# A change to a kernel

A Trainium2 kernel in Tile. Each change is traced through the code before it is run; then its result is given, and at the end why.

## The inputs

From the reference program:

~~~python
D_MODEL = 1024
BATCH = 1
SEQ = 256
DEPTH = 2
HEAD_DIM = 64
BLOCK = 128
A_GROUPS = ((128, 1), (512, 4), (2048, 16))
A_HEADS = 12
A_W = A_HEADS * HEAD_DIM
B_Q_HEADS = 16
B_KV_HEADS = 2
B_WINDOW = 128
B_QW = B_Q_HEADS * HEAD_DIM
B_KVW = B_KV_HEADS * HEAD_DIM
C_HEADS = 8
C_KEY_DIM = 64
C_VAL_DIM = 128
C_CHUNK = 128
C_QK = C_HEADS * C_KEY_DIM
C_V = C_HEADS * C_VAL_DIM
N_BRANCH = 3
D_FF = 2816
ROPE_THETA = 10000.0
LN_EPS = 1e-5
ALPHA = (2.0 * DEPTH) ** 0.25
BETA = (8.0 * DEPTH) ** -0.25
IN_SPLITS = (A_W, A_W, A_W, A_W, A_W, A_W, A_W, A_W, A_W, B_QW, B_KVW, B_KVW, C_QK, C_QK, C_V, C_V, N_BRANCH * D_MODEL)
V_COLS = (2, 5, 8, 11, 14)
IN_COLS = sum(IN_SPLITS)
kernel_name = 'hybrid_dilated_swa_retention_macaron_deepnorm'
_drawn_inputs = setup_inputs
def setup_inputs(seed: int = 0) -> dict:
    key = jax.random.key(seed)
    ks = jax.random.split(key, 20)
    f32 = jnp.float32
    def nrm(k, shape, scale):
        return jax.random.normal(k, shape, f32) * scale
    x = jax.random.normal(ks[0], (BATCH, SEQ, D_MODEL), f32)
    offsets = jax.random.randint(ks[1], (BATCH, 1), 0, 4096, dtype=jnp.int32)
    positions = (jnp.arange(SEQ, dtype=jnp.int32)[None, :] + offsets).astype(jnp.int32)
    col_scale = jnp.concatenate([jnp.full((n,), BETA if i in V_COLS else 1.0, f32) for i, n in enumerate(IN_SPLITS)])
    w_in = nrm(ks[2], (DEPTH, D_MODEL, IN_COLS), D_MODEL ** -0.5) * col_scale
    gate_bias = nrm(ks[3], (DEPTH, N_BRANCH * D_MODEL), 0.02)
    attn_sinks = nrm(ks[4], (DEPTH, B_Q_HEADS), 0.5)
    w_proj_a = nrm(ks[5], (DEPTH, A_W, D_MODEL), BETA * A_W ** -0.5)
    w_proj_b = nrm(ks[6], (DEPTH, B_QW, D_MODEL), BETA * B_QW ** -0.5)
    w_proj_c = nrm(ks[7], (DEPTH, C_V, D_MODEL), BETA * C_V ** -0.5)
    w_out = nrm(ks[8], (DEPTH, D_MODEL, D_MODEL), BETA * D_MODEL ** -0.5)
    ffn1_up = nrm(ks[9], (DEPTH, D_MODEL, 2 * D_FF), D_MODEL ** -0.5)
    ffn1_down = nrm(ks[10], (DEPTH, D_FF, D_MODEL), BETA * D_FF ** -0.5)
    ffn2_up = nrm(ks[11], (DEPTH, D_MODEL, 2 * D_FF), D_MODEL ** -0.5)
    ffn2_down = nrm(ks[12], (DEPTH, D_FF, D_MODEL), BETA * D_FF ** -0.5)
    ln1_g = 1.0 + nrm(ks[13], (DEPTH, D_MODEL), 0.02)
    ln1_b = nrm(ks[14], (DEPTH, D_MODEL), 0.02)
    ln2_g = 1.0 + nrm(ks[15], (DEPTH, D_MODEL), 0.02)
    ln2_b = nrm(ks[16], (DEPTH, D_MODEL), 0.02)
    ln3_g = 1.0 + nrm(ks[17], (DEPTH, D_MODEL), 0.02)
    ln3_b = nrm(ks[18], (DEPTH, D_MODEL), 0.02)
    return {'x': x, 'positions': positions, 'w_in': w_in, 'gate_bias': gate_bias, 'attn_sinks': attn_sinks,
            'w_proj_a': w_proj_a, 'w_proj_b': w_proj_b, 'w_proj_c': w_proj_c, 'w_out': w_out,
            'ffn1_up': ffn1_up, 'ffn1_down': ffn1_down, 'ffn2_up': ffn2_up, 'ffn2_down': ffn2_down,
            'ln1_g': ln1_g, 'ln1_b': ln1_b, 'ln2_g': ln2_g, 'ln2_b': ln2_b, 'ln3_g': ln3_g, 'ln3_b': ln3_b}
def setup_inputs(seed=0):
    import zlib
    import numpy as np
    out = dict(_drawn_inputs(seed))
    spreads = {}
    factors = {'gate_bias': 64.0, 'attn_sinks': 25.19, 'w_proj_a': 4.295, 'w_proj_b': 4.003}
    for name, (base, spread) in spreads.items():
        noise = np.random.default_rng([zlib.crc32(name.encode()), seed]).standard_normal(out[name].shape)
        drawn = base * np.exp(spread * noise) if base else spread * noise
        out[name] = __import__('jax').numpy.asarray(drawn.astype(out[name].dtype))
    for name, factor in factors.items():
        out[name] = (out[name] * factor).astype(out[name].dtype)
    return out
~~~

## The kernel

This version passes the check below. Parts that the changes do not touch are left out, as marked.

~~~python
import math
from collections import deque
from contextlib import ExitStack
import numpy as np
import concourse.bass as bass
import concourse.tile as tile
from concourse import mybir
F32 = mybir.dt.float32
F32R = mybir.dt.float32r
BF16 = mybir.dt.bfloat16
I32 = mybir.dt.int32
AF = mybir.ActivationFunctionType
OP = mybir.AluOpType
PS = bass.MemoryType.PSUM
S, D, DEPTH, DFF = 256, 1024, 2, 2816
NA, HB, HC = 12, 16, 8
ALPHA = float(np.float32((2.0 * DEPTH) ** 0.25))
EPS = float(np.float32(1e-5))
NEG = -1e30
AW = 768
OFF_QB = 9 * AW
OFF_KB = OFF_QB + 1024
OFF_CQ = OFF_KB + 256
OFF_CK = OFF_CQ + 512
OFF_CV = OFF_CK + 512
OFF_CG = OFF_CV + 1024
OFF_G = OFF_CG + 1024
NEAR_ORDER = np.concatenate([np.arange(r, 128, 4) for r in range(4)])
HEAD_ORDER = np.array([16 * (n // 32) + n % 16 + 32 * (n % 32 // 16) for n in range(64)])
SWAP = [i ^ 16 for i in range(32)]
def up_cols(j):
    return np.concatenate([np.arange(256 * j, 256 * j + 256), DFF + np.arange(256 * j, 256 * j + 256)])
def a_cols(part, s):
    return part * AW + 256 * s + np.arange(256)
def roped(cols):
    return cols.reshape(-1, 64)[:, HEAD_ORDER].reshape(-1)
def mixer_chunks():
    out = []
    for n in range(2):
        out.append(("cv", n, OFF_CV + 512 * n + np.arange(512)))
    out.append(("cq", 0, roped(OFF_CQ + np.arange(512))))
    out.append(("ck", 0, roped(OFF_CK + np.arange(512))))
    for n in range(2):
        out.append(("bq", n, roped(OFF_QB + 512 * n + np.arange(512))))
    aqk = lambda s, g: out.append(("aqk", (s, g), np.concatenate([roped(a_cols(3 * g, s)), roped(a_cols(3 * g + 1, s))])))
    out.append(("bkv", 0, np.concatenate([roped(OFF_KB + np.arange(128)), OFF_KB + 128 + np.arange(128), a_cols(2, 0)])))
    for n in range(2):
        out.append(("cg", n, OFF_CG + 512 * n + np.arange(512)))
    for s in range(3):
        for g in range(3):
            aqk(s, g)
        if s == 1:
            out.append(("av0", 0, np.concatenate([a_cols(2, 1), a_cols(2, 2)])))
        out.append(("avf", s, np.concatenate([a_cols(5, s), a_cols(8, s)])))
    return out
def k_groups(kt):
    r = kt % 4
    return ([(0, r)] if r else []) + [(k, 4) for k in range(r, kt, 4)]
def plan():
    out = []
    std = lambda n: 512 * n + np.arange(512)
    def ffn(w):
        for j in range(11):
            out.append((w + "_up", "up", j, up_cols(j), 8))
        for n in range(2):
            out.append((w + "_down", "down", n, std(n), 22))
    ffn("ffn1")
    for kind, arg, cols in mixer_chunks():
        out.append(("w_in", kind, arg, cols, 8))
    gate = lambda b, n: out.append(("w_in", "gate", (b, n), OFF_G + 1024 * b + std(n), 8))
    proj = lambda b, n, w, kt: out.append((w, "proj", (b, n), std(n), kt))
    for n in range(2):
        proj(1, n, "w_proj_b", 8)
    for n in range(2):
        gate(1, n)
    for b, w, kt in ((2, "w_proj_c", 8), (0, "w_proj_a", 6)):
        for n in range(2):
            gate(b, n)
            proj(b, n, w, kt)
    for n in range(2):
# ... lines 81 to 83 left out
def unit_order():
    p = plan()
    units = [(c, k, n) for c, (_, _, _, _, kt) in enumerate(p) for k, n in k_groups(kt)]
    return p, units
def masks():
    i = np.arange(256)
    near = 128 + NEAR_ORDER[:, None] - i
    far = np.arange(128)[:, None] % 64 - i[:64]
    d = i[128:, None] - i
    ok = [(near >= 0) & (near <= 128), far >= 0, (far >= 0) & (far % 4 == 0), (d >= 0) & (d <= 127)]
    return np.ascontiguousarray(np.where(np.concatenate(ok, axis=1), 0.0, NEG).astype(np.float32))
def decay():
    f = np.float32
    h = np.arange(HC, dtype=f)
    lg = np.log1p(-np.exp2(f(-5.0) - h))
    i = np.arange(256, dtype=f)
    rel = i[None, :] - np.arange(128, dtype=f)[:, None]
    t = np.exp(lg[:, None, None] * np.maximum(rel, f(0.0)))
    t = np.where(rel >= 0, t, f(0.0)) * f(0.125)
    return np.ascontiguousarray(t.transpose(1, 0, 2)).astype(f)
class Kernel:
    PREP = 3
    STAGE = 3
    SLABS = 8
    def __init__(self, ctx, tc, a):
        self.tc, self.nc, self.a = tc, tc.nc, a
        self.ctx = ctx
        pool = lambda n, **k: ctx.enter_context(tc.tile_pool(name=n, **k))
        self.per = pool("per", bufs=1)
        self.wst = pool("wst", bufs=self.STAGE)
# ... lines 114 to 116 left out
        self.pt = pool("pt", bufs=1, space=PS)
        self.p1 = pool("p1", bufs=1, space=PS)
        self.tasks, self.fresh = [[], []], []
        self.pairs = []
        self.last = -3
        self.waiting = deque()
        self.now = 0
    def start(self, gen):
        self.fresh.append(gen)
    def queue(self, gen, kind):
        self.waiting.append((self.now + 2, gen, kind))
    def step(self, gens):
        alive = []
        for g in gens:
            try:
                next(g)
                alive.append(g)
            except StopIteration:
                pass
        return alive
    def tick(self, half):
        self.pairs = self.step(self.pairs)
        alive = self.step(self.tasks[half])
        kind = self.waiting and self.waiting[0][0] <= self.now and self.waiting[0][2]
        if kind and {"two": half == 1, "pair": self.now >= self.last + 4, "quad": not self.pairs}[kind]:
            g = self.waiting.popleft()[1]
            next(g)
            (alive if kind == "two" else self.pairs).append(g)
            self.last = self.now
        self.tasks[half] = alive + self.fresh
        self.fresh = []
        self.now += 1
    def busy(self):
        return self.waiting or self.fresh or self.pairs or self.tasks[0] or self.tasks[1]
    def drain(self):
        while self.busy():
            self.tick(0)
            self.tick(1)
    def build_units(self):
        self.chunks, self.units = [], []
        off = 0
        for l in range(DEPTH):
            p, us = unit_order()
            base = len(self.chunks)
            for c, (w, kind, arg, cols, kt) in enumerate(p):
                self.chunks.append(dict(layer=l, gemm=w, kind=kind, arg=arg, kt=kt, left=[0, 0], ps=[None, None],
                                        idx=c))
            for c, k, n in us:
                self.units.append((base + c, k, n, off))
                off += 128 * n * 512
        for c, k, n, _ in self.units:
# ... lines 168 to 172 left out
    def dma_until(self, u):
        while self.dma_next <= min(u, len(self.units) - 1):
            _, _, n, off = self.units[self.dma_next]
            t = self.wst.tile([128, 4, 512], F32, name="ws")
            w = self.a["w"]
            src = bass.AP(tensor=w.tensor, offset=w.offset + off, ap=[[n * 512, 128], [1, n * 512]])
            self.nc.sync.dma_start(t[:, :n].rearrange("p k n -> p (k n)"), src)
            self.staged[self.dma_next] = t
            self.dma_next += 1
    def dma_early(self, v, k):
        _, _, n, off = self.units[v]
        if k == 0:
            self.staged[v] = self.wst.tile([128, 4, 512], F32, name="ws")
            self.ready[v] = tuple(self.whl.tile([128, 4, 512], F32R, name=x) for x in ("wh", "wl"))
            self.dma_next = self.hi_next = self.lo_next = v + 1
        w = self.a["w"]
        self.nc.sync.dma_start(self.staged[v][:, k], bass.AP(tensor=w.tensor, offset=w.offset + off + 512 * k,
                                                             ap=[[n * 512, 128], [1, 512]]))
    def split_early(self, v, ks):
        for k in ks:
            self.split(*(x[:, k] for x in self.ready[v]), self.staged[v][:, k])
        if k == 3:
            self.dma_until(v + self.STAGE)
    def hi_until(self, u):
        while self.hi_next <= min(u, len(self.units) - 1):
            v = self.hi_next
            n = self.units[v][2]
            self.dma_until(v)
            wh = self.whl.tile([128, 4, 512], F32R, name="wh")
            wl = self.whl.tile([128, 4, 512], F32R, name="wl")
            self.ready[v] = (wh, wl)
            self.nc.scalar.activation(wh[:, :n], self.staged[v][:, :n], AF.Copy)
            self.hi_next += 1
    def lo_until(self, u):
        self.hi_until(u)
        while self.lo_next <= min(u, len(self.units) - 1):
            v = self.lo_next
            n = self.units[v][2]
            ws = self.staged.pop(v)
            wh, wl = self.ready[v]
            self.nc.vector.tensor_tensor(wl[:, :n], ws[:, :n], wh[:, :n].bitcast(F32), op=OP.subtract)
            self.lo_next += 1
            self.dma_until(v + self.STAGE)
    def mm_unit(self, u, t, mid=None, tick=False):
        nc = self.nc
        c, k0, n, _ = self.units[u]
        ch = self.chunks[c]
        if ch["ps"][t] is None:
            ch["ps"][t] = self.acc.tile([128, 512], F32, name="acc")
        ps = ch["ps"][t]
        wh, wl = self.ready[u]
        if k0 == 0 and t == 0:
            if ch["kind"] == "avf" and ch["arg"] == 2:
                assert self.b_done == 4
                self.queue_yT(1, 8)
            elif ch["kind"] == "gate" and ch["arg"] == (2, 0):
                self.queue_yT(2, 8)
            elif ch["kind"] == "gate" and ch["arg"] == (0, 0):
                self.drain()
                self.queue_yT(0, 6)
        ch["left"][t] -= 1
        parts = self.parts(ch, t)
        for i, (c0, c1, f) in enumerate(parts):
            for k in range(n):
                if mid and k == n // 2:
                    mid()
                pairs = f(k0 + k, wh[:, k], wl[:, k])
                for j, (a, b) in enumerate(pairs):
                    first = k0 + k == 0 and i == 0 and j == 0
                    last = ch["left"][t] == 0 and k == n - 1 and j == 2
                    nc.tensor.matmul(ps[:, c0:c1], a, b, start=first, stop=last, skip_group_check=len(parts) > 1)
        if tick:
            self.tick(t)
        if ch["left"][t] == 0:
            getattr(self, "done_" + ch["kind"])(ch, t, ps)
            ch["ps"][t] = None
    def parts(self, ch, t):
        kind = ch["kind"]
        def pairs(k):
            if kind == "down":
                return self.hT[0][:, k], self.hT[1][:, k]
            if kind in ("proj", "out"):
                hi, lo = (self.mT if kind == "out" else self.yT[ch["arg"][0]])[k // 4]
                return hi[:, k % 4], lo[:, k % 4]
            return self.xT[0][:, k], self.xT[1][:, k]
        def tokens(i, order, c0=0, c1=512):
            def f(k, wh, wl):
                h, l = (order(v, i) for v in pairs(k))
                return (l, wh[:, c0:c1]), (h, wl[:, c0:c1]), (h, wh[:, c0:c1])
            return f
        def channels(b):
            def f(k, wh, wl):
                h, l = pairs(k)
                c = slice(128 * b, 128 * b + 128)
                return (wl[:, c], h), (wh[:, c], l), (wh[:, c], h)
            return f
        nat = lambda v, i: v[:, 128 * i:128 * i + 128]
        if kind in ("cq", "ck", "bq", "aqk", "gate", "proj") or kind == "up" and ch["arg"] > 1 or kind == "bkv" and t == 0:
# ... lines 271 to 274 left out
    def setup(self):
        nc, a = self.nc, self.a
        self.x = [self.per.tile([128, 1024], F32, name=f"x{t}") for t in range(2)]
        self.ident = self.per.tile([128, 128], F32, name="ident")
# ... lines 279 to 292 left out
        self.xT = [self.per.tile([128, 8, 256], F32R, name=f"xT{i}") for i in range(2)]
        self.mask = self.per.tile([128, 640], F32, name="mask")
        self.sink = self.per.tile([128, DEPTH, HB], F32, name="sink")
        self.nhalf = self.per.tile([128, 4], F32, name="nhalf")
        nc.vector.memset(self.nhalf, -0.5)
        self.cos = self.per.tile([128, 256], F32, name="cos")
        self.sin = self.per.tile([128, 256], F32, name="sin")
        self.gbias = self.per.tile([128, DEPTH, 3, 8], F32, name="gbias")
        self.st = [self.per.tile([128, 2, 6], F32, name=f"st{t}") for t in range(2)]
    def warm_up(self, n):
        if n == 6:
            self.zero = self.fp.tile([128, 512], BF16, name="zero")
            self.nc.vector.memset(self.zero, 0.0)
            self.warm = self.p1.tile([128, 512], F32, name="S", bufs=2)
        for _ in range(n):
            self.nc.tensor.matmul(self.warm, self.zero[:, :128], self.zero, start=True, stop=True)
    def late_setup(self):
        nc, a, p = self.nc, self.a, self.fp
        sk, ps = a["attn_sinks"], a["pos"]
        pos = p.tile([128, 256], I32, name="pos")
        freq = p.tile([128, 2], F32, name="freq")
# ... lines 314 to 323 left out
        ang = p.tile([128, 256], F32, name="ang")
        n = p.tile([128, 256], F32, name="n")
# ... lines 326 to 341 left out
        nc.scalar.activation(self.sin, ang, AF.Sin, scale=freq[:, 1:2])
# ... lines 343 to 348 left out
    def load_gain(self, queue, which, l, tiles):
        self.g, self.b = tiles
        for t, n in ((self.g, "g"), (self.b, "b")):
            v = self.a[f"ln{which}_{n}"]
            queue.dma_start(t, bass.AP(tensor=v.tensor, offset=v.offset + l * D, ap=[[0, 128], [1, D]]))
    def split(self, hi, lo, ps):
        self.nc.scalar.activation(hi, ps, AF.Copy)
        self.nc.vector.tensor_tensor(lo, ps, hi.bitcast(F32), op=OP.subtract)
    def x_transposes(self, t, js=(0, 1)):
        nc = self.nc
        for j in js:
            pool, tag, n = ((self.pt, "T", 1), (self.p1, "S", 2))[j]
            ps = pool.tile([128, 4, 128], F32, name=tag, bufs=n)
            for k in range(4):
                c = 512 * j + 128 * k
                nc.tensor.transpose(ps[:, k], self.x[t][:, c:c + 128], self.ident)
            sl = lambda v: v[:, 4 * j:4 * j + 4, 128 * t:128 * t + 128]
            self.split(sl(self.xT[0]), sl(self.xT[1]), ps)
    def residual(self, t, n, ps, scale):
        nc = self.nc
        xs = self.x[t][:, 512 * n:512 * n + 512]
        nc.vector.scalar_tensor_tensor(xs, xs, scale, ps, op0=OP.mult, op1=OP.add)
        nc.vector.bn_stats(self.st[t][:, n], xs)
    def norm(self, t, eps):
        nc = self.nc
        mv = self.sml.tile([128, 2], F32, name="mv")
        nc.vector.bn_aggr(mv, self.st[t])
        rs = self.sml.tile([128, 1], F32, name="rs")
        nc.vector.tensor_scalar(rs, mv[:, 1:2], eps, None, op0=OP.add)
        nc.gpsimd.tensor_tensor(rs, rs, self.nhalf[:, 0:1], op=OP.pow)
        for n in range(2):
            sl = slice(512 * n, 512 * n + 512)
            xs = self.x[t][:, sl]
            nc.vector.scalar_tensor_tensor(xs, xs, mv[:, 0:1], self.g[:, sl], op0=OP.subtract, op1=OP.mult)
            nc.vector.scalar_tensor_tensor(xs, xs, rs, self.b[:, sl], op0=OP.mult, op1=OP.add)
    def done_up(self, ch, t, ps):
        nc, j = self.nc, ch["arg"]
        if j > 1:
            if t == 0:
                self.sa = self.fp.tile([128, 512], F32, name="sa", bufs=2)
                nc.scalar.activation(self.sa, ps, AF.Silu)
                return
            h = self.fp.tile([128, 2, 256], F32, name="h", bufs=2)
# ... lines 392 to 394 left out
        sa = self.fp.tile([128, 512], F32, name="sa", bufs=2)[:, :256]
        nc.scalar.activation(sa, ps[:, :256], AF.Silu)
        if t == 0:
            self.h = self.fp.tile([128, 2, 256], F32, name="h", bufs=2)
# ... lines 399 to 401 left out
    def h_transposes(self, j, h):
        nc = self.nc
        ps = self.pt.tile([128, 2, 256], F32, name="T")
        for b in range(2):
            for t in range(2):
                nc.tensor.transpose(ps[:, b, 128 * t:128 * t + 128], h[:, t, 128 * b:128 * b + 128], self.ident)
        self.split(self.hT[0][:, 2 * j:2 * j + 2], self.hT[1][:, 2 * j:2 * j + 2], ps)
        yield
    def done_down(self, ch, t, ps):
        n = ch["arg"]
        self.residual(t, n, ps, 2.0 * ALPHA)
        if n == 1:
            self.norm(t, 4.0 * EPS)
    def rope(self, dst, ps):
        nc = self.nc
        n = ps.shape[1]
        t1, t2 = (self.mp.tile([128, 2, 256], F32, name="rt", bufs=3)[:, :n] for _ in range(2))
        trig = lambda v: v[:, None, :].to_broadcast([128, n, 256])
        nc.vector.stream_shuffle(t2, ps, SWAP)
        nc.vector.tensor_tensor(t1, ps, trig(self.cos), op=OP.mult)
        nc.vector.tensor_tensor(t2, t2, trig(self.sin), op=OP.mult)
        dst(t1, t2)
    def roped(self, half, ps, slab, order="nat"):
        dst = slab[:, 2 * half:2 * half + 2]
        ps = ps.rearrange("p (b t) -> p b t", b=2)
        def add(t1, t2):
            if order == "nat":
                self.nc.vector.tensor_tensor(dst, t1, t2, op=OP.add)
                return
            for b in range(2):
                if order == "quad":
                    v = lambda x: x[:, b].rearrange("p (a c) -> p c a", c=4)
                    d = dst[:, b].rearrange("p (c a) -> p c a", c=4)
                else:
                    v = lambda x: x[:, b].rearrange("p (t a c) -> p t c a", t=2, c=4)
                    d = dst[:, b].rearrange("p (t c a) -> p t c a", t=2, c=4)
                self.nc.vector.tensor_tensor(d, v(t1), v(t2), op=OP.add)
        self.rope(add, ps)
    def new_slab(self):
        return self.mp.tile([128, 4, 256], F32, name="slab", bufs=self.SLABS)
    def new_y(self, form="p (t c) -> p t c", n=2):
        d = dict(zip("bt" if n == 8 else "tc", (n, 2048 // n)))
        return self.mp.tile([128, 2048], F32, name="y", bufs=3).rearrange(form, **d)
    def done_aqk(self, ch, t, ps):
        s, g = ch["arg"]
        if t == 0:
            self.aqk[s, g] = self.new_slab()
        self.roped(t, ps, self.aqk[s, g], "quad" if g else "nat" if t else "near")
    def done_av0(self, ch, t, ps):
        if t == 0:
            self.vn = self.mp.tile([128, 2, 2, 256], F32, name="vn")
        self.nc.scalar.activation(self.vn[:, :, t], ps.rearrange("p (s c) -> p s c", s=2), AF.Copy)
    def done_avf(self, ch, t, ps):
        nc, s = self.nc, ch["arg"]
        if t == 0:
            self.vf[s] = self.mp.tile([128, 4, 256], F32, name="va", bufs=2)
            self.stage = self.new_slab().rearrange("p (t g) c -> p t g c", t=2)
        nc.scalar.activation(self.stage[:, t], ps.rearrange("p (g c) -> p g c", g=2), AF.Copy)
        for r in range(4):
            for g in range(2):
                p0 = 64 * g + 32 * t
                nc.gpsimd.dma_start(self.vf[s][p0:p0 + 32, r], self.stage[r::4, t, g])
        if t == 1:
            self.queue(self.a_quad(s), "quad")
    def done_bkv(self, ch, t, ps):
        nc = self.nc
        if t == 1:
            self.y[0] = self.new_y("p (b t) -> p b t", 8)
            nc.scalar.activation(self.y[0][:, 6:8], ps.rearrange("p (t c) -> p t c", t=2), AF.Copy)
            for n in range(2):
                for b in range(4):
                    self.queue(self.b_pair(n, b), "pair")
            return
        self.kb = self.mp.tile([128, 2, 256], F32, name="kb")
        self.vb = self.mp.tile([128, 2, 128], F32, name="vb")
        def add(t1, t2):
            for n in range(2):
                r = slice(64 * n, 64 * n + 64)
                for e in range(2):
                    nc.vector.tensor_tensor(self.kb[64 * e:64 * e + 64, n], t1[r, 0], t2[r, 0], op=OP.add)
        self.rope(add, ps[:, None, :256])
        vT = self.mp.tile([128, 512], F32, name="rt", bufs=3)
        nc.scalar.activation(vT[:, :256], ps[:, 256:], AF.Copy)
        self.start(self.vb_task(vT))
    def vb_task(self, vT):
        nc = self.nc
        ps = self.pt.tile([128, 2, 128], F32, name="T")
        for t in range(2):
            nc.tensor.transpose(ps[:, t], vT[:, 128 * t:128 * t + 128], self.ident)
        nc.scalar.activation(self.vb, ps, AF.Copy)
        yield
    def probs(self, spare=False):
        p = self.far_probs() if spare else self.mp.tile([128, 768], F32, name="an", bufs=2)
        return p[:, :768].rearrange("p (e k) -> p e k", e=2)
    def far_probs(self):
        return self.mp.tile([128, 1024], F32, name="af")
    def two_S(self):
        return [self.p1.tile([128, 512], F32, name="S", bufs=2) for _ in range(2)]
    def transpose_p(self, P, lo, hi, spare=False):
        nc = self.nc
        ps = self.p1.tile([128, 512], F32, name="S", bufs=2) if spare else self.pt.tile([128, 512], F32, name="T")
        for i in range(lo, hi):
            nc.tensor.transpose(ps[:, 128 * (i - lo):128 * (i - lo) + 128], P[:, 128 * i:128 * i + 128], self.ident)
        nc.scalar.activation(P[:, 128 * lo:128 * hi], ps[:, :128 * (hi - lo)], AF.Copy)
    def pair_scores(self, q, k):
        Sp = self.two_S()
        for t in range(2):
            for e in range(2):
                r = slice(64 * e, 64 * e + 64)
                self.nc.tensor.matmul(Sp[e][:, 128 * t:128 + 256 * t], q[r, 128 * t:128 * t + 128],
                                      k[r, :128 * t + 128], start=True, stop=True)
        return Sp
    def masked(self, P, Sp, mask, mx):
        self.nc.vector.tensor_tensor_reduce(out=P, in0=Sp, in1=mask, op0=OP.add, op1=OP.max, scale=1.0, scalar=-3e38,
                                            accum_out=mx)
    def exp(self, P, nm, den):
        self.nc.scalar.activation(P, P, AF.Exp, bias=nm, scale=0.125, accum_out=den)
    TILES = (slice(0, 128), slice(128, 384))
    def near_scores(self, s, b, stat):
        nc = self.nc
        k = self.aqk[s, 0]
        Sp = self.pair_scores(k[:, b], k[:, 2 + b])
        P = self.probs()
        mx = self.sml.tile([128, 2, 2], F32, name="mx")
        for e in range(2):
            for t in range(2):
                self.masked(P[:, e, self.TILES[t]], Sp[e][:, self.TILES[t]], self.mask[:, 128 - 128 * t:256], mx[:, t, e:e + 1])
        nc.vector.tensor_scalar(stat[:, 0, :, 2 * b:2 * b + 2], mx, -0.125, None, op0=OP.mult)
        for e in range(2):
            h = 2 * b + e
            for t in range(2):
                self.exp(P[:, e, self.TILES[t]], stat[:, 0, t, h:h + 1], stat[:, 1, t, h:h + 1])
        return P
    def far_scores(self, s, stat):
        nc = self.nc
        Sp = self.two_S()
        for b in range(2):
            for rp in range(2):
                for g in range(2):
                    k = self.aqk[s, g + 1]
                    c0 = 256 * b + 128 * rp + 64 * g
                    for e in range(2):
                        for c in range(2):
                            r = slice(64 * e, 64 * e + 64)
                            tq = slice(64 * (2 * rp + c), 64 * (2 * rp + c) + 64)
                            nc.tensor.matmul(Sp[e][64 * c:64 * c + 64, c0:c0 + 64], k[r, b, tq], k[r, 2 + b, tq],
                                             start=True, stop=True)
        P = self.far_probs()
        mx = self.sml.tile([128, 2, 4], F32, name="fx")
        for b in range(2):
            for e in range(2):
                h = 2 * b + e
                for rp in range(2):
                    c0 = 256 * b + 128 * rp
                    self.masked(P[:, 256 * h + 128 * rp:256 * h + 128 * rp + 128], Sp[e][:, c0:c0 + 128],
                                self.mask[:, 256:384], mx[:, rp, h:h + 1])
        nc.vector.tensor_scalar(stat[:, 0], mx, -0.125, None, op0=OP.mult)
        for h in range(4):
            for rp in range(2):
                self.exp(P[:, 256 * h + 128 * rp:256 * h + 128 * rp + 128], stat[:, 0, rp, h:h + 1], stat[:, 1, rp, h:h + 1])
        return P
    def a_quad(self, s):
        nc = self.nc
        new = lambda n: self.sml.tile([128, 2, 2, 4], F32, name=n, bufs=2)
        near, far, moved, f, w = (new(n) for n in ("near", "far", "moved", "af", "aw"))
        places = [(slice(32 * r, 32 * r + 32), t, slice(64 * (r % 2) + 32 * t, 64 * (r % 2) + 32 * t + 32), r // 2)
                  for r in range(4) for t in range(2)]
        P = []
        for b in range(2):
            P.append(self.near_scores(s, b, near))
            yield
            yield
        for rows, t, to, rp in places:
            nc.gpsimd.tensor_copy(moved[to, :, rp], near[rows, :, t])
        F = self.far_scores(s, far)
        yield
        yield
        top = self.sml.tile([128, 2, 4], F32, name="top", bufs=2)
        nc.vector.tensor_tensor(top, moved[:, 0], far[:, 0], op=OP.min)
        for g, x in enumerate((moved, far)):
            nc.vector.tensor_tensor(f[:, g], top, x[:, 0], op=OP.subtract)
        nc.scalar.activation(f, f, AF.Exp)
        for g, x in enumerate((moved, far)):
            nc.vector.tensor_tensor(w[:, g], f[:, g], x[:, 1], op=OP.mult)
        nc.vector.tensor_tensor(top, w[:, 0], w[:, 1], op=OP.add)
        nc.vector.reciprocal(top, top)
        for g in range(2):
            nc.vector.tensor_tensor(f[:, g], f[:, g], top, op=OP.mult)
        fn = self.sml.tile([128, 2, 4], F32, name="fn", bufs=2)
        for rows, t, to, rp in places:
            nc.scalar.activation(fn[rows, t], f[to, 0, rp], AF.Copy)
        yield
        yield
        for b in range(2):
            for e in range(2):
                for t in range(2):
                    sl = P[b][:, e, self.TILES[t]]
                    nc.scalar.activation(sl, sl, AF.Copy, scale=fn[:, t, 2 * b + e:2 * b + e + 1])
        for h in range(4):
            for rp in range(2):
                sl = F[:, 256 * h + 128 * rp:256 * h + 128 * rp + 128]
                nc.scalar.activation(sl, sl, AF.Copy, scale=f[:, 1, rp, h:h + 1])
        yield
        yield
        for x, n in ((P[0], 6), (P[1], 6), (F, 8)):
            x = x.rearrange("p e k -> p (e k)") if n == 6 else x
            self.transpose_p(x, 0, 4)
            self.transpose_p(x, 4, n, spare=True)
            yield
        yield
        self.a_values(s, P, F)
    def a_values(self, s, P, F):
        nc = self.nc
        U = self.p1.tile([128, 2, 256], F32, name="U")
        near = self.y[0][:, 6:8] if s == 0 else self.vn[:, s - 1]
        mm = lambda out, v, p, first, last: nc.tensor.matmul(out, v, p, start=first, stop=last, skip_group_check=True)
        for b in range(2):
            head = lambda e: (U[64 * e:64 * e + 64, b], slice(64 * (2 * b + e), 64 * (2 * b + e) + 64), P[b][:, e],
                              F[:, 256 * (2 * b + e):256 * (2 * b + e) + 256])
            for e in range(2):
                u, v, p, _ = head(e)
                mm(u.rearrange("p (r t a) -> p t r a", r=4, t=2), near[:, 0, v], p[:, 0:256], True, False)
            for e in range(2):
                u, v, p, _ = head(e)
                mm(u.rearrange("p (r t a) -> p t r a", r=4, t=2)[:, 1], near[:, 1, v], p[:, 256:384], False, False)
            for r in range(4):
                for e in range(2):
                    u, v, _, p = head(e)
                    mm(u[:, 64 * r:64 * r + 64], self.vf[s][:, r, v], p[:, 64 * r:64 * r + 64], False, r == 3)
        nc.scalar.activation(self.y[0][:, 2 * s:2 * s + 2].rearrange("p b (a r) -> p b r a", r=4),
                             U.rearrange("p b (r a) -> p b r a", r=4), AF.Copy)
    def done_bq(self, ch, t, ps):
        n = ch["arg"]
        if t == 0:
            self.bq[n] = self.new_slab()
            if n == 0:
                self.y[1] = self.new_y("p (b t) -> p b t", 8)
        self.roped(t, ps, self.bq[n])
    def b_pair(self, n, b):
        nc, l = self.nc, self.layer
        Sp = self.pair_scores(self.bq[n][:, b], self.kb[:, n])
        P = self.b_p[n, b] = self.probs((4 * n + b) % 3 == 2)
        mx, nm, den, es = (self.sml.tile([128, 2, 2], F32, name=x) for x in ("bmx", "bnm", "bden", "bes"))
        h = 8 * n + 2 * b
        for e in range(2):
            sk = self.sink[:, l, h + e:h + e + 1]
            for t in range(2):
                self.masked(P[:, e, self.TILES[t]], Sp[e][:, self.TILES[t]], self.mask[:, 512 - 128 * t:640], mx[:, e, t:t + 1])
            nc.vector.tensor_scalar(mx[:, e], mx[:, e], 0.125, sk, op0=OP.mult, op1=OP.max)
        nc.vector.tensor_scalar(nm, mx, -1.0, None, op0=OP.mult)
        for e in range(2):
            sk = self.sink[:, l, h + e:h + e + 1]
            for t in range(2):
                self.exp(P[:, e, self.TILES[t]], nm[:, e, t:t + 1], den[:, e, t:t + 1])
            nc.scalar.activation(es[:, e], mx[:, e], AF.Exp, bias=sk, scale=-1.0)
        yield
        yield
        nc.vector.tensor_tensor(den, den, es, op=OP.add)
        nc.vector.reciprocal(den, den)
        for e in range(2):
            for t in range(2):
                sl = P[:, e, self.TILES[t]]
                nc.scalar.activation(sl, sl, AF.Copy, scale=den[:, e, t:t + 1])
        yield
        yield
        x = P.rearrange("p e k -> p (e k)")
        self.transpose_p(x, 0, 4)
        yield
        self.transpose_p(x, 4, 6)
        if b % 2 == 0:
            return
        yield
        U = self.p1.tile([128, 2, 256], F32, name="U")
        v = self.vb[:, :, 64 * n:64 * n + 64]
        for i in range(2):
            p = self.b_p[n, b - 1 + i]
            for j in range(2):
                for e in range(2):
                    u = U[64 * e:64 * e + 64, i]
                    nc.tensor.matmul(u[:, 128 * j:], v[:, j], p[:, e, 256 * j:256 + 128 * j], start=j == 0, stop=j == 1,
                                     skip_group_check=True)
        nc.scalar.activation(self.y[1][:, 4 * n + b - 1:4 * n + b + 1], U, AF.Copy)
        self.b_done += 1
    def done_cq(self, ch, t, ps):
        if t == 0:
            self.cqk = [self.new_slab(), None]
        self.roped(t, ps, self.cqk[0])
    def done_ck(self, ch, t, ps):
        if t == 0:
            self.cqk[1] = self.new_slab()
        self.roped(t, ps, self.cqk[1])
        if t == 1:
            for p in range(HC // 2):
                self.queue(self.c_pair(p), "two")
            self.dec = []
            for i in range(2):
                d = self.new_slab()
                self.nc.gpsimd.dma_start(d, self.a["decay"][:, 4 * i:4 * i + 4])
                self.dec.append(d)
    def done_cg(self, ch, t, ps):
        nc, n = self.nc, ch["arg"]
        assert self.c_done >= 4 * n + 4
        z = self.mp.tile([128, 512], F32, name="rt", bufs=3)
        nc.scalar.activation(z, ps, AF.Silu)
        y = self.y[2][:, t, 512 * n:512 * n + 512]
        nc.vector.tensor_tensor(y, y, z, op=OP.mult)
    def done_cv(self, ch, t, ps):
        n = ch["arg"]
        if n == 0 and t == 0:
            self.y[2] = self.new_y()
        if t == 0:
            self.cv[n] = self.mp.tile([128, 4, 256], F32, name="va", bufs=2).rearrange("p (t a) c -> p t (a c)", t=2)
        self.nc.scalar.activation(self.cv[n][:, t], ps, AF.Copy)
    def c_pair(self, p):
        nc = self.nc
        Sp = self.two_S()
        Q, K = ([x[64 * e:64 * e + 64, p] for e in range(2)] for x in self.cqk)
# ... lines 719 to 722 left out
        A = self.probs(p == 2)
# ... lines 724 to 730 left out
        U = self.p1.tile([128, 2, 2, 128], F32, name="U")
# ... lines 732 to 737 left out
        st = self.sml.tile([128, 4, 6], F32, name="cst", bufs=2)
        mv = self.sml.tile([128, 4, 2], F32, name="cmv", bufs=2)
# ... lines 740 to 745 left out
        rs = self.sml.tile([128, 4], F32, name="crs", bufs=2)
# ... lines 747 to 754 left out
    def pair(self):
        return tuple(self.mp.tile([128, 4, 256], F32R, name="slab", bufs=self.SLABS) for _ in range(2))
    def queue_yT(self, br, nb):
        self.yT[br] = {}
        for half in range(2):
            self.tasks[half].append(self.yT_task(br, range(2 * half, nb, 4)))
    def yT_task(self, br, blocks):
        nc = self.nc
        for b in blocks:
            if b // 4 not in self.yT[br]:
                self.yT[br][b // 4] = self.pair()
            if br == 2:
                ps = self.pt.tile([128, 2, 256], F32, name="T")
# ... lines 768 to 776 left out
    def done_gate(self, ch, t, ps):
        nc, (br, n) = self.nc, ch["arg"]
        g = self.mp.tile([128, 512], F32, name="rt", bufs=3)
        self.gate[n, t] = g
        for i in range(2):
            sl = slice(256 * i, 256 * i + 256)
            b = 4 * n + 2 * t + i
            nc.scalar.activation(g[:, sl], ps[:, sl], AF.Sigmoid, bias=self.gbias[:, ch["layer"], br, b:b + 1])
        if br == 1:
            m = self.m[:, 2 * n + t]
            nc.vector.tensor_tensor(m, m, g, op=OP.mult)
    def done_proj(self, ch, t, ps):
        nc, (br, n) = self.nc, ch["arg"]
        if br == 1 and n == 0 and t == 0:
            self.m = self.mp.tile([128, 2048], F32, name="y", bufs=3).rearrange("p (n c) -> p n c", n=4)
# ... lines 792 to 796 left out
        nc.vector.tensor_tensor(g, ps, g, op=OP.mult)
        nc.vector.tensor_tensor(m, m, g, op=OP.add)
        if br == 0:
# ... lines 800 to 803 left out
            if n == 1 and t == 1:
                self.load_gain(self.nc.gpsimd, 2, ch["layer"], [self.mp.tile([128, 1024], F32, name="slab", bufs=self.SLABS)
                                                for _ in range(2)])
    def done_out(self, ch, t, ps):
        n = ch["arg"]
        self.residual(t, n, ps, ALPHA)
        if n == 1:
            self.norm(t, EPS)
    def open_phase(self, kind, l):
        es = ExitStack()
        if kind == "ffn":
            self.fp = es.enter_context(self.tc.tile_pool(name="ffn", bufs=1, reuse_waits="tile"))
            self.hT = [self.fp.tile([128, 22, 256], F32R, name=f"hT{i}") for i in range(2)]
        else:
            self.mp = es.enter_context(self.tc.tile_pool(name="mix", bufs=1, reuse_waits="tile"))
# ... lines 819 to 824 left out
    def run(self):
        self.build_units()
        self.setup()
        W = 3
# ... lines 829 to 835 left out
        for i, ((l, name), s, e) in enumerate(phases):
# ... lines 837 to 860 left out
            for u in range(first, e - W):
                if u == s + 8 and name != "mix":
                    self.load_gain(self.nc.sync, which[name], l, [self.fp.tile([128, 1024], F32, name=f"gain{j}") for j in range(2)])
# ... lines 864 to 884 left out
    def phase_name(self, c):
        g = self.chunks[c]["gemm"]
        return g[:4] if g.startswith("ffn") else "mix"
def build(tc, a):
    with ExitStack() as ctx:
        k = Kernel(ctx, tc, a)
        ctx.enter_context(tc.manual_schedule())
        k.run()
# ... lines 893 to 917 left out
def freq():
    inv = np.power(np.float32(10000.0), -np.arange(32, dtype=np.float32) / np.float32(32)).astype(np.float32)
    c = HEAD_ORDER[np.arange(128) % 64]
    return np.ascontiguousarray(np.stack([inv[c % 32], np.where(c < 32, -1.0, 1.0)], axis=1).astype(np.float32))
def kernel(**inputs):
# ... lines 923 to 926 left out
    for name, v in host_arrays(inputs).items():
        arrays[f"in_{name}_dram"] = v
        aps[name] = nc.dram_tensor(f"in_{name}_dram", v.shape, mybir.dt.from_np(v.dtype), kind="ExternalInput").ap()
    aps["out"] = nc.dram_tensor("out_0_dram", (1, S, D), F32, kind="ExternalOutput").ap()
# ... lines 931 to 935 left out
~~~

## The check

Each version is built for the chip and then run in the instruction-level simulator with its race detector on. The run must end, and the outputs must be finite and agree with the reference within bounds. A version can fail by a data race, a semaphore race, a deadlock, NaN or inf, wrong values, a read of memory that it has not written, or a refusal by the build. The simulator fills memory that was never written with NaN and refuses most reads of bytes that still belong to an earlier tile. Tile gives a tile its slot at its first write; tiles of one tag take their slots in the order in which the code first writes them, while other ready work may be reordered; a deadlock over slots is found when the kernel is built.

## Change 1, to the kernel above

~~~diff
--- before.py
+++ after.py
@@ -36,16 +36,17 @@
     return cols.reshape(-1, 64)[:, HEAD_ORDER].reshape(-1)
 def mixer_chunks():
     out = []
-    for n in range(2):
-        out.append(("cv", n, OFF_CV + 512 * n + np.arange(512)))
+    bq = lambda n: out.append(("bq", n, roped(OFF_QB + 512 * n + np.arange(512))))
     out.append(("cq", 0, roped(OFF_CQ + np.arange(512))))
     out.append(("ck", 0, roped(OFF_CK + np.arange(512))))
     for n in range(2):
-        out.append(("bq", n, roped(OFF_QB + 512 * n + np.arange(512))))
-    aqk = lambda s, g: out.append(("aqk", (s, g), np.concatenate([roped(a_cols(3 * g, s)), roped(a_cols(3 * g + 1, s))])))
-    out.append(("bkv", 0, np.concatenate([roped(OFF_KB + np.arange(128)), OFF_KB + 128 + np.arange(128), a_cols(2, 0)])))
+        out.append(("cv", n, OFF_CV + 512 * n + np.arange(512)))
+    bq(0)
     for n in range(2):
         out.append(("cg", n, OFF_CG + 512 * n + np.arange(512)))
+    bq(1)
+    out.append(("bkv", 0, np.concatenate([roped(OFF_KB + np.arange(128)), OFF_KB + 128 + np.arange(128), a_cols(2, 0)])))
+    aqk = lambda s, g: out.append(("aqk", (s, g), np.concatenate([roped(a_cols(3 * g, s)), roped(a_cols(3 * g + 1, s))])))
     for s in range(3):
         for g in range(3):
             aqk(s, g)
@@ -118,7 +119,7 @@
         self.p1 = pool("p1", bufs=1, space=PS)
         self.tasks, self.fresh = [[], []], []
         self.pairs = []
-        self.last = -3
+        self.room = {"pair": 0, "quad": 0}
         self.waiting = deque()
         self.now = 0
     def start(self, gen):
@@ -138,11 +139,12 @@
         self.pairs = self.step(self.pairs)
         alive = self.step(self.tasks[half])
         kind = self.waiting and self.waiting[0][0] <= self.now and self.waiting[0][2]
-        if kind and {"two": half == 1, "pair": self.now >= self.last + 4, "quad": not self.pairs}[kind]:
+        if kind and (half == 1 if kind == "two" else self.now >= self.room[kind]):
             g = self.waiting.popleft()[1]
             next(g)
             (alive if kind == "two" else self.pairs).append(g)
-            self.last = self.now
+            if kind != "two":
+                self.room = {"pair": self.now + 3, "quad": self.now + (7 if kind == "pair" else 15)}
         self.tasks[half] = alive + self.fresh
         self.fresh = []
         self.now += 1
@@ -497,12 +499,17 @@
         return self.mp.tile([128, 1024], F32, name="af")
     def two_S(self):
         return [self.p1.tile([128, 512], F32, name="S", bufs=2) for _ in range(2)]
-    def transpose_p(self, P, lo, hi, spare=False):
+    def transposes(self, groups, spare):
         nc = self.nc
         ps = self.p1.tile([128, 512], F32, name="S", bufs=2) if spare else self.pt.tile([128, 512], F32, name="T")
-        for i in range(lo, hi):
-            nc.tensor.transpose(ps[:, 128 * (i - lo):128 * (i - lo) + 128], P[:, 128 * i:128 * i + 128], self.ident)
-        nc.scalar.activation(P[:, 128 * lo:128 * hi], ps[:, :128 * (hi - lo)], AF.Copy)
+        copies, c = [], 0
+        for P, lo, hi in groups:
+            n = 128 * (hi - lo)
+            for i in range(lo, hi):
+                nc.tensor.transpose(ps[:, c + 128 * (i - lo):c + 128 * (i - lo) + 128], P[:, 128 * i:128 * i + 128], self.ident)
+            copies.append((P[:, 128 * lo:128 * hi], ps[:, c:c + n]))
+            c += n
+        return lambda: [nc.scalar.activation(d, x, AF.Copy) for d, x in copies]
     def pair_scores(self, q, k):
         Sp = self.two_S()
         for t in range(2):
@@ -517,23 +524,20 @@
     def exp(self, P, nm, den):
         self.nc.scalar.activation(P, P, AF.Exp, bias=nm, scale=0.125, accum_out=den)
     TILES = (slice(0, 128), slice(128, 384))
-    def near_scores(self, s, b, stat):
-        nc = self.nc
-        k = self.aqk[s, 0]
-        Sp = self.pair_scores(k[:, b], k[:, 2 + b])
+    def near_max(self, Sp, b, stat):
         P = self.probs()
         mx = self.sml.tile([128, 2, 2], F32, name="mx")
         for e in range(2):
             for t in range(2):
                 self.masked(P[:, e, self.TILES[t]], Sp[e][:, self.TILES[t]], self.mask[:, 128 - 128 * t:256], mx[:, t, e:e + 1])
-        nc.vector.tensor_scalar(stat[:, 0, :, 2 * b:2 * b + 2], mx, -0.125, None, op0=OP.mult)
+        self.nc.vector.tensor_scalar(stat[:, 0, :, 2 * b:2 * b + 2], mx, -0.125, None, op0=OP.mult)
+        return P
+    def near_exp(self, P, b, stat):
         for e in range(2):
             h = 2 * b + e
             for t in range(2):
                 self.exp(P[:, e, self.TILES[t]], stat[:, 0, t, h:h + 1], stat[:, 1, t, h:h + 1])
-        return P
-    def far_scores(self, s, stat):
-        nc = self.nc
+    def far_scores(self, s):
         Sp = self.two_S()
         for b in range(2):
             for rp in range(2):
@@ -544,72 +548,86 @@
                         for c in range(2):
                             r = slice(64 * e, 64 * e + 64)
                             tq = slice(64 * (2 * rp + c), 64 * (2 * rp + c) + 64)
-                            nc.tensor.matmul(Sp[e][64 * c:64 * c + 64, c0:c0 + 64], k[r, b, tq], k[r, 2 + b, tq],
-                                             start=True, stop=True)
-        P = self.far_probs()
+                            self.nc.tensor.matmul(Sp[e][64 * c:64 * c + 64, c0:c0 + 64], k[r, b, tq], k[r, 2 + b, tq],
+                                                  start=True, stop=True)
+        return Sp
+    FAR = [(h, rp, slice(256 * h + 128 * rp, 256 * h + 128 * rp + 128)) for h in range(4) for rp in range(2)]
+    def far_max(self, Sp, stat):
+        F = self.far_probs()
         mx = self.sml.tile([128, 2, 4], F32, name="fx")
-        for b in range(2):
-            for e in range(2):
-                h = 2 * b + e
-                for rp in range(2):
-                    c0 = 256 * b + 128 * rp
-                    self.masked(P[:, 256 * h + 128 * rp:256 * h + 128 * rp + 128], Sp[e][:, c0:c0 + 128],
-                                self.mask[:, 256:384], mx[:, rp, h:h + 1])
-        nc.vector.tensor_scalar(stat[:, 0], mx, -0.125, None, op0=OP.mult)
-        for h in range(4):
-            for rp in range(2):
-                self.exp(P[:, 256 * h + 128 * rp:256 * h + 128 * rp + 128], stat[:, 0, rp, h:h + 1], stat[:, 1, rp, h:h + 1])
-        return P
+        for h, rp, sl in self.FAR:
+            c0 = 256 * (h // 2) + 128 * rp
+            self.masked(F[:, sl], Sp[h % 2][:, c0:c0 + 128], self.mask[:, 256:384], mx[:, rp, h:h + 1])
+        self.nc.vector.tensor_scalar(stat[:, 0], mx, -0.125, None, op0=OP.mult)
+        return F
     def a_quad(self, s):
         nc = self.nc
         new = lambda n: self.sml.tile([128, 2, 2, 4], F32, name=n, bufs=2)
         near, far, moved, f, w = (new(n) for n in ("near", "far", "moved", "af", "aw"))
         places = [(slice(32 * r, 32 * r + 32), t, slice(64 * (r % 2) + 32 * t, 64 * (r % 2) + 32 * t + 32), r // 2)
                   for r in range(4) for t in range(2)]
+        k = self.aqk[s, 0]
+        def move(i):
+            for rows, t, to, rp in places:
+                nc.gpsimd.tensor_copy(moved[to, i, rp], near[rows, i, t])
         P = []
         for b in range(2):
-            P.append(self.near_scores(s, b, near))
+            Sp = self.pair_scores(k[:, b], k[:, 2 + b])
             yield
+            P.append(self.near_max(Sp, b, near))
             yield
-        for rows, t, to, rp in places:
-            nc.gpsimd.tensor_copy(moved[to, :, rp], near[rows, :, t])
-        F = self.far_scores(s, far)
-        yield
+            self.near_exp(P[b], b, near)
+        move(0)
+        Sp = self.far_scores(s)
+        yield
+        F = self.far_max(Sp, far)
+        move(1)
         yield
         top = self.sml.tile([128, 2, 4], F32, name="top", bufs=2)
         nc.vector.tensor_tensor(top, moved[:, 0], far[:, 0], op=OP.min)
         for g, x in enumerate((moved, far)):
             nc.vector.tensor_tensor(f[:, g], top, x[:, 0], op=OP.subtract)
+        for h, rp, sl in self.FAR:
+            self.exp(F[:, sl], far[:, 0, rp, h:h + 1], far[:, 1, rp, h:h + 1])
+        yield
         nc.scalar.activation(f, f, AF.Exp)
+        yield
         for g, x in enumerate((moved, far)):
             nc.vector.tensor_tensor(w[:, g], f[:, g], x[:, 1], op=OP.mult)
         nc.vector.tensor_tensor(top, w[:, 0], w[:, 1], op=OP.add)
         nc.vector.reciprocal(top, top)
         for g in range(2):
             nc.vector.tensor_tensor(f[:, g], f[:, g], top, op=OP.mult)
+        yield
         fn = self.sml.tile([128, 2, 4], F32, name="fn", bufs=2)
         for rows, t, to, rp in places:
             nc.scalar.activation(fn[rows, t], f[to, 0, rp], AF.Copy)
-        yield
-        yield
         for b in range(2):
             for e in range(2):
                 for t in range(2):
                     sl = P[b][:, e, self.TILES[t]]
                     nc.scalar.activation(sl, sl, AF.Copy, scale=fn[:, t, 2 * b + e:2 * b + e + 1])
-        for h in range(4):
-            for rp in range(2):
-                sl = F[:, 256 * h + 128 * rp:256 * h + 128 * rp + 128]
-                nc.scalar.activation(sl, sl, AF.Copy, scale=f[:, 1, rp, h:h + 1])
-        yield
-        yield
-        for x, n in ((P[0], 6), (P[1], 6), (F, 8)):
-            x = x.rearrange("p e k -> p (e k)") if n == 6 else x
-            self.transpose_p(x, 0, 4)
-            self.transpose_p(x, 4, n, spare=True)
-            yield
-        yield
-        self.a_values(s, P, F)
+        yield
+        for h, rp, sl in self.FAR:
+            nc.scalar.activation(F[:, sl], F[:, sl], AF.Copy, scale=f[:, 1, rp, h:h + 1])
+        yield
+        x = [p.rearrange("p e k -> p (e k)") for p in P]
+        a = self.transposes([(x[0], 0, 4)], False), self.transposes([(x[0], 4, 6), (x[1], 0, 2)], True)
+        yield
+        for c in a:
+            c()
+        a = self.transposes([(x[1], 2, 6)], True)
+        yield
+        a()
+        a = self.transposes([(F, 0, 4)], False), self.transposes([(F, 4, 8)], True)
+        yield
+        for c in a:
+            c()
+        yield
+        U = self.a_values(s, P, F)
+        yield
+        nc.scalar.activation(self.y[0][:, 2 * s:2 * s + 2].rearrange("p b (a r) -> p b r a", r=4),
+                             U.rearrange("p b (r a) -> p b r a", r=4), AF.Copy)
     def a_values(self, s, P, F):
         nc = self.nc
         U = self.p1.tile([128, 2, 256], F32, name="U")
@@ -628,8 +646,7 @@
                 for e in range(2):
                     u, v, _, p = head(e)
                     mm(u[:, 64 * r:64 * r + 64], self.vf[s][:, r, v], p[:, 64 * r:64 * r + 64], False, r == 3)
-        nc.scalar.activation(self.y[0][:, 2 * s:2 * s + 2].rearrange("p b (a r) -> p b r a", r=4),
-                             U.rearrange("p b (r a) -> p b r a", r=4), AF.Copy)
+        return U
     def done_bq(self, ch, t, ps):
         n = ch["arg"]
         if t == 0:
@@ -640,6 +657,7 @@
     def b_pair(self, n, b):
         nc, l = self.nc, self.layer
         Sp = self.pair_scores(self.bq[n][:, b], self.kb[:, n])
+        yield
         P = self.b_p[n, b] = self.probs((4 * n + b) % 3 == 2)
         mx, nm, den, es = (self.sml.tile([128, 2, 2], F32, name=x) for x in ("bmx", "bnm", "bden", "bes"))
         h = 8 * n + 2 * b
@@ -649,25 +667,26 @@
                 self.masked(P[:, e, self.TILES[t]], Sp[e][:, self.TILES[t]], self.mask[:, 512 - 128 * t:640], mx[:, e, t:t + 1])
             nc.vector.tensor_scalar(mx[:, e], mx[:, e], 0.125, sk, op0=OP.mult, op1=OP.max)
         nc.vector.tensor_scalar(nm, mx, -1.0, None, op0=OP.mult)
+        yield
         for e in range(2):
             sk = self.sink[:, l, h + e:h + e + 1]
             for t in range(2):
                 self.exp(P[:, e, self.TILES[t]], nm[:, e, t:t + 1], den[:, e, t:t + 1])
             nc.scalar.activation(es[:, e], mx[:, e], AF.Exp, bias=sk, scale=-1.0)
         yield
-        yield
         nc.vector.tensor_tensor(den, den, es, op=OP.add)
         nc.vector.reciprocal(den, den)
+        yield
         for e in range(2):
             for t in range(2):
                 sl = P[:, e, self.TILES[t]]
                 nc.scalar.activation(sl, sl, AF.Copy, scale=den[:, e, t:t + 1])
         yield
-        yield
         x = P.rearrange("p e k -> p (e k)")
-        self.transpose_p(x, 0, 4)
-        yield
-        self.transpose_p(x, 4, 6)
+        a = self.transposes([(x, 4, 6)], True), self.transposes([(x, 0, 4)], False)
+        yield
+        for c in a:
+            c()
         if b % 2 == 0:
             return
         yield
@@ -680,6 +699,7 @@
                     u = U[64 * e:64 * e + 64, i]
                     nc.tensor.matmul(u[:, 128 * j:], v[:, j], p[:, e, 256 * j:256 + 128 * j], start=j == 0, stop=j == 1,
                                      skip_group_check=True)
+        yield
         nc.scalar.activation(self.y[1][:, 4 * n + b - 1:4 * n + b + 1], U, AF.Copy)
         self.b_done += 1
     def done_cq(self, ch, t, ps):
~~~

### Trace

1. Hunks in order.
 - `mixer_chunks`: order becomes cq, ck, cv0, cv1, bq0, cg0, cg1, bq1, bkv, aqk...; touches tags `slab`, `va`, `y`.
 - `__init__`/`tick`: `last` is replaced by `room`; pairs start 3 ticks apart, a quad 7 after a pair and 15 after a quad.
 - `transpose_p` becomes `transposes`: it returns a closure that does the ACT copies later; PSUM tags `T` (pool `pt`, bufs=1) and `S` (bufs=2).
 - `near_scores`/`far_scores` are split into scores, max and exp; tags `S`, `an`, `af`, `mx`, `fx`.
 - `a_quad`: 17 steps; `move(0)`, `move(1)`; PSUM tiles `S`, `T`, `U` live across yields.
 - `a_values` returns `U`; its copy to `self.y[0]` comes one step later.
 - `b_pair`: 9 steps, same kind of split.

2. Clock. `k_groups(8)` gives (0,4), (4,4): two units, two halves, so 4 ticks per chunk if each `mm_unit` ticks. The call in `run` is left out. The printed `yT_task` loop supports this rate: `range(2 * half, nb, 4)` gives blocks 0,4 and 2,6, four steps in all. They are queued at avf2, exactly one chunk before proj(1,0) reads them.

3. Does the c part read `cv` too early? Let ck end at tick N. `queue` gives N+2, and `half == 1` gives starts at N+3, 5, 7, 9. cv0 half 1 is written after tick N+3, cv1 half 1 after N+7. Pair 0 takes its second step at N+5; pair 2, the first to need cv1, at N+9. The yields of `c_pair` are left out, so a read in a first step cannot be ruled out from print. `self.probs(p == 2)` gives pair 2 the spare buffer, which suits an `A` that lives past the second step. Allocation of `y[2]` at cv0 half 0 comes after tick N+2, before any pair starts. cg0 still has three chunks between ck and itself (cv0, cv1, bq0 against bq0, bq1, bkv), so `assert self.c_done >= 4 * n + 4` meets the same tick counts.

4. Slab order is still cq, ck, dec0, dec1, bq0, bq1, aqk.... `va` is cv0, cv1, vf; `y` is y2, y0, y1. No order changed in any of these tags.

5. Starts after bkv, which ends at tick M. Pairs: M+2, 5, 8, 11, 14, 17, 20, 23. `vb_task` enters `tasks[1]` at M-1 and runs at M+1, before the first pair. avf0 ends at M+16; a_quad(0) needs `room["quad"]` = 23+7, so M+30. avf1 ends at M+36; a_quad(1) starts at M+45. avf2 ends at M+52; a_quad(2) is eligible at 54 and has room at 60, so M+60.

6. Does `an` (bufs=2) overflow? A pair allocates in step 1; the odd pair's matmul is step 7. Pairs 0 and 1 hold both slots until pair 1's step 7 at M+12. Pair 3 allocates at M+12, and `step` runs pair 1 first. Pair 4 allocates at 15 beside pair 3. Pairs 5 and 2 share `af`: pair 2's is freed at 18 by pair 3, stepped before pair 5 allocates at 18. Pair 7 allocates at 24, after pair 5's matmul of that tick. a_quad(0) allocates at 31, with pair 7's matmul at 30. Quad to quad: `a_values` at start+15, next allocation at start+16. Each hand-over comes out in order, though some by list order alone.

7. `S`: a pair's scores are held from step 0 to 1, its spare from 5 to 6. With spacing 3, step 5 falls at s+2 and step 6 at s+3, stepped before the next pair starts. In `a_quad`, steps 11, 12, 13 free each `S` by calling the closure before the next `transposes`. Two slots suffice.

8. `slab` (8 slots). At M+46 the live set is aqk(1,*) and aqk(2,*), 6. Tick 48 adds the first yT pair: 8. Tick 49 steps a_quad(1) step 4 (`far_scores`), the last read of aqk(1,*): 5. Tick 50 adds two, then stage2: 8. Tick 51 frees the stage. It fits at exactly 8.

9. Data in `a_quad`. `move(0)` copies the max part after both `near_max` calls; `move(1)` the sums after both `near_exp`. `FAR` keeps h = 2b+e with `Sp[h % 2]` and `256 * (h // 2)`. Groups (x0,4..6) and (x1,0..2) fill 256+256 columns, then x1 2..6 and F 0..4, 4..8. Every block of P[0], P[1] and F is transposed once and copied back once before `a_values`. `FAR` uses only builtins and its own loop variables, so the class body evaluates. Values agree with the old ones.

10. `b_done`: the last pair, started at M+23, reaches step 8 at M+31; the assert for avf2 is at M+48. `U` is written at start+7 and copied at start+8; odd pairs are 6 apart, so one slot suffices. a_quad(0) writes it only at M+45.

11. `T` has one slot. Who else takes it while a closure is pending? `a_quad` holds it from step 11 to step 12 and from step 13 to step 14. For a_quad(2): M+71 to 72 and M+73 to 74. `yT_task` with `br == 2` takes `ps = self.pt.tile([128, 2, 256], F32, name="T")`. Its queueing is at `ch["arg"] == (2, 0)` of gate. After avf2: proj(1,0) 52-55, proj(1,1) 56-59, gate(1,0) 60-63, gate(1,1) 64-67, gate(2,0) from 68. The tasks therefore step at 68 (b=0), 69 (b=2), 70 (b=4), 71 (b=6).

12. Tick M+71, half 1. `self.pairs = self.step(self.pairs)` runs first: a_quad(2) step 11 writes `T` with four transposes and yields with the ACT copy unissued. Then `self.step(self.tasks[half])` runs block 6, whose transposes need `T`. PE must wait for the release of the old tile, that is for `c()` at M+72. Block 6 must evacuate its own `T`; those lines are left out. `split` begins with an ACT activation, the form `h_transposes` uses, and evacuation in the same step is what lets tasks at consecutive ticks share one slot. That activation precedes `c()` in ACT's code order.

13. The wait cycle: PE's block 6 transposes wait for ACT's `c()` copy; that copy stands behind block 6's ACT read; the read waits for the PE transposes. The Trainium skill's PSUM page states ScalarE's queue is strict FIFO, so issued order cannot be escaped. `tc.manual_schedule()` suggests the code order is the issue order. Were ready copies allowed ahead, the cycle would vanish; that is the remaining doubt. In the old code `transpose_p` issued transposes and copy in one step, so `T` was never held across a yield.

14. Among the other `T` users, br 1 skips the `T` branch, `h_transposes` belongs to the FFN, and `vb_task` runs at M+1, before any hold. a_quad(0) holds at 41-44 and a_quad(1) at 56-59, with no br 2 task active. The collision is only at M+71.

15. Weighing: values, `an`, `S`, `slab` and asserts close. The single-slot `T` held over a yield meets block 6 of branch 2 and forms a slot cycle, which the build should find. The forecast is a deadlock, with doubt over reordering and the unprinted lines of `yT_task` and `run`.

Verdict before the run: it deadlocks (chance of passing: 36 in 100).

### Result

The version deadlocked.

~~~text
DeadlockException: Deadlock detected!
Tile T_5823 (needed by I-5824, InstMatmult from kernel.py::790) is waiting for a slot of tag 'T' (without tag= or offset=, a tile's tag is its name) of pool 'pt' (bufs=1); all of that tag's slots are held by T_5813.
Tile ws_5834 (needed by I-5835, InstDMACopy from kernel.py::181) is waiting for a slot of tag 'ws' (without tag= or offset=, a tile's tag is its name) of pool 'wst' (bufs=3); all of that tag's slots are held by ws_5570, ws_5645, ws_5740.
If the tiles on a line above must be live at the same time, raise bufs= for their tag or give some of them another tag.
  line 951, in kernel: with tile.TileContext(nc) as tc:
~~~

## Trying a fix

Steps 12 and 13 of the trace found it: `T_5823`, needed by `I-5824` in `yT_task`, waits for the single slot of `T` in pool `pt`, held by `T_5813`, the tile of `a_quad` pending across a yield. The stalled `ws_5834` follows from that.

~~~diff
--- before.py
+++ after.py
@@ -613,5 +613,5 @@
         yield
         x = [p.rearrange("p e k -> p (e k)") for p in P]
-        a = self.transposes([(x[0], 0, 4)], False), self.transposes([(x[0], 4, 6), (x[1], 0, 2)], True)
+        a = self.transposes([(x[0], 0, 4)], True), self.transposes([(x[0], 4, 6), (x[1], 0, 2)], True)
         yield
         for c in a:
@@ -620,5 +620,5 @@
         yield
         a()
-        a = self.transposes([(F, 0, 4)], False), self.transposes([(F, 4, 8)], True)
+        a = self.transposes([(F, 0, 4)], True), self.transposes([(F, 4, 8)], True)
         yield
         for c in a:
~~~

`a_quad` no longer touches `T`, and its copies stay one step late. In `S` it now holds two tiles after step 11, one after step 12 and two after step 13, each freed before the next write, so `bufs=2` suffices. Quads start 15 ticks apart, after the last pair's spare tile is freed. An unprinted user of `S`, or a hidden fault behind this deadlock, is the remaining risk; passing is likely. Chance of passing: 82 in 100.

The patched version passed the check.

The pass confirms that a hold of `T` in `a_quad` was the fault and that two `S` slots suffice; the patched version was not run on a chip. It cures the fault for the check and keeps the late copies. It gives up a buffer: step 12's transposes now wait for a copy of step 11. No run tested either line alone; by the ticks of step 11 only the first line's hold, from M+71, meets a block of branch 2. `b_pair` still holds `T` over a `yield`, safe only by its timetable.

## Why change 1 failed

The rule comes from the message and the code: the one slot of `T` is released only after its tile's last reader, so a hold over a `yield` deadlocks when another generator asks for `T` meanwhile and the pending copy stands, in its engine's order, behind work that needs the new tile. The message names neither the maker of `T_5813` nor the copies: the ten numbers 5813 to 5822 fit the two tiles and eight transposes of step 11, and block 6's ScalarE read, in left-out lines, is inferred. Before the change, `transpose_p` issued transposes and copy together, which protected the same `yT_task` lines whatever the timetable.

On a chip. The build stops while the instructions are being ordered, so no program exists and nothing reaches a chip.

The trace in hindsight. The forecast was right, and by the real cause. Steps 11, 12 and 13 decided it. Recounted, 17 steps of `a_quad`, starts at M+30, M+45, M+60 and the gate at M+68 all hold. Two side steps are slightly off, without effect on the forecast. Step 8 counts 8 slabs at tick 48, but `aqk[1, 0]` is last read by `pair_scores` in step 2 of `a_quad(1)`, at M+47, so the count is 7; the peak of 8 comes at tick 50. Step 7 says that steps 11, 12 and 13 free each `S`; they take it, and steps 12, 13 and 14 free it. The list of step 14 leaves out `b_pair`, which holds `T` from its step 5 to its step 6; those holds lie between M+7 and M+29 and meet no printed user of `T`.

Steps 2, 11, 12 and 13 rested on left-out lines of `run` and `yT_task`; step 3 on those of `c_pair`. The result settles the doubt of step 13: the builder did not move the copy ahead of block 6. The patched version shows that the values are right and that the slots of `slab` and `an` suffice, as steps 6, 8 and 9 conclude; those of `S` suffice even with two more tiles per quad than step 7 counted.

To carry over. When a tile's last use is moved past a `yield`, list all else that takes a slot of the same tag and count the slots held at each tick against `bufs`, including which list is stepped first within one tick. Where none is free, see whether the pending use stands behind work that needs the new tile.
